# A change to a kernel

A Trainium2 kernel in raw Bass. Each change is traced through the code before it is run; then its result is given, and at the end why.

## The inputs

From the reference program:

~~~python
D_MODEL = 1024
BATCH = 1
SEQ = 256
DEPTH = 1
CHUNK = 64
N_MEM = 256
EPS = 1e-6
SB_HEADS = 8
SB_HEAD_DIM = 64
SB_WIDTH = SB_HEADS * SB_HEAD_DIM
SB_Q_BLOCK = 128
GDN_HEADS = 4
GDN_HEAD_DIM = 128
GDN_WIDTH = GDN_HEADS * GDN_HEAD_DIM
CONV_WIDTH = 4
X_HEADS = 4
X_HEAD_DIM = D_MODEL // X_HEADS
PEER_HEADS = 8
PEER_KEYS = 128
PEER_EXPERTS = PEER_KEYS * PEER_KEYS
PEER_TOPK = 16
PEER_QDIM = 256
PEER_TOKEN_BLOCK = 128
IN_SPLIT_SIZES = (SB_WIDTH, SB_WIDTH, SB_WIDTH, GDN_WIDTH, GDN_WIDTH, GDN_WIDTH, GDN_WIDTH,
                  GDN_HEADS, GDN_HEADS, D_MODEL, D_MODEL)
IN_COLS = 3 * SB_WIDTH + 4 * GDN_WIDTH + 2 * GDN_HEADS + 2 * D_MODEL
DEPTH_2 = 2
D_FF = 2816
NSA_HEADS = 8
NSA_KV_GROUPS = 2
HEAD_DIM = 64
NSA_WIDTH = NSA_HEADS * HEAD_DIM
KV_WIDTH = NSA_KV_GROUPS * HEAD_DIM
CMP_BLOCK = 32
CMP_STRIDE = 16
CMP_HIDDEN = 128
SLC_BLOCK = 64
RATIO = SLC_BLOCK // CMP_STRIDE
SLC_TOP_N = 16
WINDOW = 512
Q_BLOCK = 128
FORCE_BONUS = 1e4
CONV_K = 3
def setup_inputs(seed=0):
    out = dict(first_inputs(seed))
    for name, value in second_inputs(seed + 1).items():
        if name != "x":
            out[name + "_2"] = value
    return out
def setup_inputs(seed=0):
    import zlib
    import numpy as np
    out = dict(_drawn_inputs(seed))
    spreads = {}
    factors = {'g_cross': 3.41,
     'l0_cmp_pe_k_2': 8.0,
     'l1_ffn1_post_g_2': 2.889,
     'l1_w_dec1_2': 8.0,
     'l1_w_dec2_2': 8.0,
     'l1_k_k_2': 2.915,
     'l1_lnx_b_2': 5.228,
     'l1_ffn2_pre_g_2': 3.286,
     'l1_ffn2_post_g_2': 4.484}
    for name, (base, spread) in spreads.items():
        noise = np.random.default_rng([zlib.crc32(name.encode()), seed]).standard_normal(out[name].shape)
        drawn = base * np.exp(spread * noise) if base else spread * noise
        out[name] = __import__('jax').numpy.asarray(drawn.astype(out[name].dtype))
    for name, factor in factors.items():
        out[name] = (out[name] * factor).astype(out[name].dtype)
    return out
~~~

## The kernel

This version passes the check below. Parts that the changes do not touch are left out, as marked.

~~~python
from contextlib import ExitStack
import numpy as np
import concourse.bass as bass
from concourse import mybir
F32 = mybir.dt.float32
F32R = mybir.dt.float32r
U32 = mybir.dt.uint32
ACT = mybir.ActivationFunctionType
ALU = mybir.AluOpType
AX = mybir.AxisListType
P = 128
D = 1024
T = 256
# ... lines 14 to 32 left out
RW_HEADS, RW_DIM = 16, 64
# ... lines 34 to 73 left out
def const_tiles():
# ... lines 75 to 94 left out
    heads = 4 * (s // 64) + np.arange(4)[None, :]
    misc[:, QUERY_SCALE:QUERY_SCALE + 4] = NSA_DIM ** -0.5 * 2.0 ** (heads + 1)
# ... lines 97 to 100 left out
class Signals:
    def __init__(self, bank):
        self.bank, self.names = bank, {}
    def __getitem__(self, name):
        if name not in self.names:
            self.names[name] = self.bank[len(self.names)]
# ... lines 107 to 114 left out
        self.engine, self.semaphore, self.count = engine, semaphore, 0
# ... lines 116 to 210 left out
        self.ps = ctx.enter_context(nc.psum_tensor("ps", [P, 8, 512], F32))
# ... lines 212 to 244 left out
    S, stale = k.stage()
# ... lines 246 to 293 left out
def keep_warm(k, pe, n, bank):
    for _ in range(n):
        pe.matmul(k.ps[:, bank, 0:T], k.const("identity"), k.consts[:, 0:2, :].rearrange("p a n -> p (a n)"),
                  start=True, stop=True)
class LateBranch:
# ... lines 299 to 303 left out
    def second(self, q):
        pair = slice(2 * q, 2 * q + 2)
# ... lines 306 to 331 left out
def feature_tiles(k, pe, bank, moving, tiles):
    for t in range(KT):
        last = product(pe, k.ps[:, bank, 0:T], tiles[:, t, :], moving[:, t, :], start=t == 0, stop=t == KT - 1)
    last.then_inc(k.w.used, 1)
def project_residual(k, parts, gain, after, next_moving, make, tokens=None):
    S, stale = k.stage()
# ... lines 338 to 422 left out
class NsaHeads:
# ... lines 424 to 446 left out
    def at(self, i):
        h, tb = self.items[i]
        g = h // NSA_REP
        return h, tb, g, h % NSA_REP, P * (tb + 1), slice(64 * g, 64 * g + 64), slice(P * tb, P * tb + P)
# ... lines 451 to 464 left out
    def tensor(self, pe, S):
# ... lines 466 to 505 left out
        def cmp_scores(j):
            pe.wait_ge(S["copied"], self.ring(self.QUERIES + max(j, 1)) + 1)
            for tb in range(TB):
                for g in range(NSA_GROUPS):
                    half, at = slice(64 * g, 64 * g + 64), 16 * (NSA_REP * tb + j)
# ... lines 511 to 530 left out
        def outputs(i):
# ... lines 532 to 542 left out
            pe.matmul(out, m["vc"][:, j, half], self.c_t[:, NSA_GROUPS * tb + g, :], start=False, stop=True)\
              .then_inc(S["outputs_ready"], 1)
# ... lines 545 to 586 left out
    def scalar(self, act, S):
# ... lines 588 to 597 left out
        def tile_high(j):
            act.wait_ge(S["outputs_ready"], 4 * j + 4)
# ... lines 600 to 636 left out
        for i in range(self.N):
            tb = self.at(i)[1]
            act.wait_ge(S["transposed"], i + 1)
            if i >= 4:
                act.wait_ge(S["outputs_ready"], i - 3)
# ... lines 642 to 653 left out
    def vector(self, v, S, own):
# ... lines 655 to 690 left out
        def compressed_shifted():
# ... lines 692 to 705 left out
            for tb in range(TB):
                at = slice(NSA_HEADS * tb, NSA_HEADS * tb + NSA_HEADS)
# ... lines 708 to 730 left out
        def block_tokens(kv, g):
            taps = m["cmp_in"][:, kv, g, :].rearrange("p (n s) -> p s n", s=TAPS)
            for a in range(2):
                half = slice(64 * a, 64 * a + 64)
# ... lines 735 to 757 left out
        for i in range(NSA_CHUNKS):
# ... lines 759 to 785 left out
            if i == self.COMPRESSED:
                v.wait_ge(S["keys_ready"], 1)
                for g in range(NSA_GROUPS):
                    half = slice(64 * g, 64 * g + 64)
# ... lines 790 to 819 left out
class RwkvNorm:
# ... lines 821 to 823 left out
    def __init__(self, k, ctx, m, parts):
        self.k, self.m, self.parts = k, m, parts
        sb = lambda name, *shape: k.sbuf(ctx, name, *shape)
        self.squares, self.spread = sb("head_squares", KT, T), sb("spread", RW_HEADS, RW_DIM)
# ... lines 828 to 832 left out
    def bank(self, q):
        return self.k.ps[:, q, :].rearrange("p (k n) -> p k n", k=2)
    def tensor(self, pe, S):
# ... lines 836 to 849 left out
        for t in range(KT):
            last = pe.matmul(k.ps[:, 4 + t // 2, T * (t % 2):T * (t % 2) + T],
                             self.spread[0:RW_HEADS, 2 * t:2 * t + 2, :].rearrange("p h n -> p (h n)"),
# ... lines 853 to 857 left out
    def scalar(self, act, S):
        k, m, y, norm = self.k, self.m, self.k.xn, self.norm
        for q in range(4):
            pair = slice(2 * q, 2 * q + 2)
            act.wait_ge(S["centred"], q + 1)
            act.activation(self.squares[:, pair, :], self.bank(q), ACT.Square).then_inc(S["head_squares"], 1)
# ... lines 864 to 869 left out
        for q in range(4):
            pair = slice(2 * q, 2 * q + 2)
            act.wait_ge(S["gated"], q + 1)
            act.activation(self.parts.high[:, pair, :], y[:, pair, :], ACT.Copy).then_inc(S["high_ready"], 1)
    def vector(self, v, S, own):
# ... lines 875 to 877 left out
        own.did(make_spread(k, v, self.spread))
# ... lines 879 to 881 left out
        def scaled(q):
            v.wait_ge(S["spread_out"], q + 1)
            for t in (2 * q, 2 * q + 1):
                own.did(v.tensor_scalar(y[:, t, :], self.bank(q)[:, t % 2, :], k.column("l1_lnx_g_2", t), None, ALU.mult))
            own.settle()
            pair = slice(2 * q, 2 * q + 2)
            v.tensor_tensor(y[:, pair, :], y[:, pair, :], self.bank(4 + q), ALU.mult).then_inc(S["scaled"], 1)
        def gated(q):
            pair = slice(2 * q, 2 * q + 2)
# ... lines 891 to 895 left out
        def low(q):
            pair = slice(2 * q, 2 * q + 2)
# ... lines 898 to 913 left out
    S, stale = k.stage()
# ... lines 915 to 981 left out
def project_in(k, m, mem, mem_parts):
    S, stale = k.stage()
# ... lines 984 to 995 left out
    with k.nc.Block() as block:
# ... lines 997 to 1004 left out
        def _(pe):
            keep_warm(k, pe, 3, 4)
            first_three = [k.w.arrived(pe) for _ in range(3)]
            for t in range(KT):
                pe.wait_ge(S["parts_ready"], t + 1)
                for bank, tiles in enumerate(first_three):
                    last = product(pe, k.ps[:, bank, 0:T], tiles[:, t, :], m["parts"][:, t, :], start=t == 0,
# ... lines 1012 to 1045 left out
        def _(v):
# ... lines 1047 to 1089 left out
            def mem_norm(i):
# ... lines 1091 to 1099 left out
                if i in MEM_REST:
                    q = MEM_REST[i]
                    pair = slice(2 * q, 2 * q + 2)
# ... lines 1103 to 1136 left out
        def _(act):
# ... lines 1138 to 1142 left out
            for i in range(COPIED):
# ... lines 1144 to 1148 left out
                if i == MEM_SQUARES:
                    act.wait_ge(k.consts_loaded, 32)
                    for half in range(2):
                        part = slice(4 * half, 4 * half + 4)
# ... lines 1153 to 1157 left out
                if i in MEM_ROUND:
                    q = MEM_ROUND[i]
                    pair = slice(2 * q, 2 * q + 2)
# ... lines 1161 to 1199 left out
def stick_breaking(k, m):
    S, stale = k.stage()
    H, SEG, SKEW = SB_HEADS, 3 * P, 3
    first = k.w.taken
    with ExitStack() as ctx:
# ... lines 1205 to 1209 left out
        def half(h):
            return slice(64 * (h % 2), 64 * (h % 2) + 64)
# ... lines 1212 to 1310 left out
HALVES = (slice(0, 64), slice(64, 128))
# ... lines 1312 to 1322 left out
def invert_tensor(k, pe, S, lt, x, u, pc, groups):
# ... lines 1324 to 1341 left out
    for i in range(n):
# ... lines 1343 to 1348 left out
        for h in range(size):
            if level < LEVELS - 1:
                for q, part in enumerate(HALVES):
                    at = slice(64 * h + 32 * q, 64 * h + 32 * q + 32)
                    pe.matmul(k.ps[part, 3 * (i % 2) + 1, at], u[:, g, h, part], block_columns(pc[:, i % 2, h, :], level, 0),
                              start=True, stop=True)
                for q, part in enumerate(HALVES):
                    at = slice(64 * h + 32 * q, 64 * h + 32 * q + 32)
# ... lines 1357 to 1368 left out
def clear_updates(k, v, own, size):
    for bank in (1, 4):
        own.did(v.memset(k.ps[:, bank:bank + 2, 0:64 * size], 0.0))
# ... lines 1372 to 1378 left out
def invert_vector(k, v, S, x, u, pc, groups, negative=False):
# ... lines 1380 to 1392 left out
    for i in range(n):
        g, level = i % groups, 1 + i // groups
        if i + 1 < n:
            mask_product(i + 1)
        v.wait_ge(S["updates_ready"], i + 1)
        if level < LEVELS - 1:
            for odd, (dst, bank) in enumerate(((x, 1), (u, 2))):
                part = level_columns(dst[:, g, :, :], level, odd)
                src = k.ps[:, 3 * (i % 2) + bank, 0:64 * size].rearrange("p (h n b) -> p h n b", h=size, b=1 << level)
                last = v.tensor_tensor(part, part, src, ALU.add if negative else ALU.subtract)
        else:
            last = v.tensor_scalar(u[0:64, g, :, 64:128], k.ps[0:64, 3 * (i % 2) + 2, 0:64 * size]
                                   .rearrange("p (h n) -> p h n", n=64), 1.0 if negative else -1.0, None, ALU.mult)
        last.then_inc(S["inverse_updated"], 1)
def four(ap):
    return ap.rearrange("p (h n) -> p h n", h=4)
def gdn_chunks(k, m):
    S, stale = k.stage()
    H = GDN_HEADS
    q, kk, vv = (lambda h: m["qkv"][:, h, :]), (lambda h: m["qkv"][:, 4 + h, :]), (lambda h: m["qkv"][:, 8 + h, :])
    with ExitStack() as ctx:
        sb = lambda name, *shape: k.sbuf(ctx, name, *shape)
        wide_g, wide_b = sb("wide_g", 2, H, P), sb("wide_beta", 2, H, P)
        sums = sb("gc_columns", 2, H)
        edge = sb("exp_gc_columns", 2, H)
        decay = sb("decay_t", 2, H, P)
        grown = sb("exp_gc_rows", H, P)
        tail, bias = sb("exp_to_end_columns", 2, H), sb("not_upto", P)
        lt, qk_t = sb("lt", 2, H, P), sb("qk_t", 2, H, P)
        x, pc = sb("inverse", 4, 2, P), sb("product", 2, 2, 64)
        inverse_t = sb("inverse_t", 2, H, P)
        groups_of_two = lambda tile: tile[:, :, :, :].rearrange("p t (a b) n -> p (t a) b n", b=2)
        u, lt_groups = groups_of_two(inverse_t), groups_of_two(lt)
        k_beta, v_beta, k_dec = sb("k_beta", 2, H, P), sb("v_beta", 2, H, P), sb("k_dec", 2, H, P)
        w_t, uu = sb("w_t", H, P), sb("u", 2, H, P)
        q_dec = sb("q_dec", H, P)
        state = m["spare"][:, 0:2, :].rearrange("p k n -> p (k n)").rearrange("p (h n) -> p h n", h=H)
        with k.nc.Block() as block:
            @block.sync
            def _(sp):
                clear(sp, stale)
            @block.tensor
            def _(pe):
                def transposes(tb, bank):
                    tok = slice(P * tb, P * tb + P)
                    for h in range(H):
                        cols = slice(P * h, P * h + P)
                        pe.transpose(k.ps[:, bank, cols], kk(h)[:, tok], k.const("identity"))
                        last = pe.transpose(k.ps[:, bank + 1, cols], vv(h)[:, tok], k.const("identity"))
                    last.then_inc(S["tokens_ready"], 1)
                for tb in range(TB):
                    pe.matmul(k.ps[:, 5, 2 * H * tb:2 * H * tb + H], k.const("upto"), m["decay"][:, 1, tb, :],
                              start=True, stop=True)
                    last = pe.matmul(k.ps[:, 5, 2 * H * tb + H:2 * H * tb + 2 * H], k.const("ones"), m["decay"][:, 1, tb, :],
                                     start=True, stop=True)
                last.then_inc(S["sums_ready"], 1)
                transposes(0, 6)
                for tb, (bank_k, bank_qk) in enumerate(((2, 3), (4, 5))):
                    tok = slice(P * tb, P * tb + P)
                    if tb:
                        pe.wait_ge(S["sums_out"], 2)
                    for h in range(H):
                        cols = slice(P * h, P * h + P)
                        pe.matmul(k.ps[:, bank_k, cols], kk(h)[:, tok], kk(h)[:, tok], start=True, stop=True)
                        pe.matmul(k.ps[:, bank_qk, cols], kk(h)[:, tok], q(h)[:, tok], start=True, stop=True)
                    pe.wait_ge(S["wide"], tb + 1)
                    if tb:
                        pe.wait_ge(S["tokens_out"], 1)
                    for h in range(H):
                        cols = slice(P * h, P * h + P)
                        pe.matmul(k.ps[:, 6 * tb, cols], wide_g[:, tb, h, :], k.const("upto"), start=True, stop=True)
                        last = pe.matmul(k.ps[:, 6 * tb + 1, cols], wide_b[:, tb, h, :], k.const("identity"),
                                         start=True, stop=True)
                    last.then_inc(S["scores_ready"], 1)
                pe.wait_ge(S["scores_read"], 1)
                transposes(1, 1)
                keep_warm(k, pe, 3, 0)
                start_tensor(k, pe, S, u, (0, 1))
                pe.wait_ge(S["grown"], 1)
                keep_warm(k, pe, 6, 6)
                start_tensor(k, pe, S, u, (2, 3))
# ... lines 1474 to 1501 stand in the diff
                    act.wait_ge(S["log_decay"], tb + 1)
                    act.activation(decay[:, tb, :, :], decay[:, tb, :, :], ACT.Exp).then_inc(S["decays"], 1)
                def tokens(tb, bank):
                    act.wait_ge(S["tokens_ready"], tb + 1)
                    for h in range(H):
                        cols = slice(P * h, P * h + P)
                        act.activation(k_beta[:, tb, h, :], k.ps[:, bank, cols], ACT.Copy, scale=edge[:, tb, h:h + 1])
                        act.activation(k_dec[:, tb, h, :], k.ps[:, bank, cols], ACT.Copy, scale=tail[:, tb, h:h + 1])
                        last = act.activation(v_beta[:, tb, h, :], k.ps[:, bank + 1, cols], ACT.Copy,
                                              scale=m["beta"][:, tb, h:h + 1])
                    last.then_inc(S["tokens_out"], 1)
                act.wait_ge(S["sums_out"], 1)
                act.activation(edge[:, :, :], sums[:, :, :], ACT.Exp).then_inc(S["edges"], 1)
                act.wait_ge(S["sums_out"], 3)
                act.activation(tail[:, :, :], tail[:, :, :], ACT.Exp).then_inc(S["tails"], 1)
                act.wait_ge(S["edges_scaled"], 1)
                act.wait_ge(S["tails"], 1)
                tokens(0, 6)
                decays(0)
                decays(1)
                act.activation(grown[:, :, :], four(k.ps[:, 6, :]), ACT.Exp).then_inc(S["grown"], 1)
                invert_scalar(k, act, S, x, (0, 1))
                tokens(1, 1)
                invert_scalar(k, act, S, x, (2, 3))
                for half in range(2):
# ... lines 1527 to 1540 stand in the diff
                def wide(tb):
                    for h in range(H):
                        v.tensor_scalar(wide_g[:, tb, h, :], k.const("ones"), m["decay"][:, 1, tb, h:h + 1],
                                        None, ALU.mult)
                        last = v.tensor_scalar(wide_b[:, tb, h, :], k.const("ones"),
                                               m["beta"][:, tb, h:h + 1], None, ALU.mult)
                    last.then_inc(S["wide"], 1)
                def log_decay(tb):
                    v.wait_ge(S["scores_ready"], tb + 1)
                    for h in range(H):
                        last = v.scalar_tensor_tensor(decay[:, tb, h, :], k.ps[:, 6 * tb, P * h:P * h + P], sums[:, tb, h:h + 1],
                                                      bias[:, :], ALU.subtract, ALU.add)
                    last.then_inc(S["log_decay"], 1)
                def scores(tb):
                    v.wait_ge(S["decays"], tb + 1)
                    own.did(v.tensor_tensor(lt[:, tb, :, :], four(k.ps[:, 2 + 2 * tb, :]), decay[:, tb, :, :], ALU.mult))
                    v.tensor_tensor(qk_t[:, tb, :, :], four(k.ps[:, 3 + 2 * tb, :]), decay[:, tb, :, :], ALU.mult)
                    own.settle()
                    v.tensor_tensor(lt[:, tb, :, :], lt[:, tb, :, :], four(k.ps[:, 6 * tb + 1, :]), ALU.mult)\
                     .then_inc(S["scores_read"], 1)
                both = k.ps[:, 5, 0:4 * H].rearrange("p (t c h) -> p t c h", t=TB, c=2)
                v.wait_ge(S["sums_ready"], 1)
                v.tensor_copy(sums[:, :, :], both[:, :, 0, :]).then_inc(S["sums_out"], 1)
                own.did(v.tensor_scalar(bias[:, :], k.const("upto"), -1.0, -NEG, ALU.add, ALU.mult))
                v.wait_ge(S["sums_out"], 1)
                v.tensor_copy(tail[:, :, :], both[:, :, 1, :]).then_inc(S["sums_out"], 1)
                wide(0)
                v.wait_ge(S["sums_out"], 2)
                v.tensor_tensor(tail[:, :, :], tail[:, :, :], sums[:, :, :], ALU.subtract).then_inc(S["sums_out"], 1)
                v.wait_ge(S["edges"], 1)
                v.tensor_tensor(edge[:, :, :], edge[:, :, :], m["beta"][:, :, :], ALU.mult).then_inc(S["edges_scaled"], 1)
                wide(1)
                own.settle()
                log_decay(0)
                scores(0)
                log_decay(1)
                for tb in range(TB):
                    if tb:
                        scores(1)
                    v.wait_ge(S["scores_read"], tb + 1)
                    level0(k, v, own, S, lt_groups, u, 2 * tb)
                    level0(k, v, own, S, lt_groups, u, 2 * tb + 1)
                v.wait_ge(S["tokens_out"], TB)
                clear_updates(k, v, own, 2)
                v.wait_ge(S["grown"], 1)
                v.tensor_tensor(q_dec[:, :, :], m["qkv"][:, 0:4, P:T], grown[:, :, :], ALU.mult)
                invert_vector(k, v, S, x, u, pc, 4)
                for half in range(2):
                    pair = slice(2 * half, 2 * half + 2)
# ... lines 1590 to 1598 stand in the diff
        self.k, self.m, self.merged, self.first = k, m, merged, k.w.taken
        sb, H = (lambda name, *shape: k.sbuf(ctx, name, *shape)), GDN_HEADS
        self.part, self.squares = sb("gated", 2, 2, T), sb("head_squares", H, T)
        self.norm, self.spread, self.select = sb("norms", 2, T), sb("spread", H, P), sb("select", 2 * H - 1)
        self.table_load = sb("table_load", 1)
    def load(self, sp):
        self.k.w.load_ahead(sp, self.first, KT)
    def tensor(self, pe, S):
        k, m, H = self.k, self.m, GDN_HEADS
        def branch(i, tiles, b, t):
            return product(pe, k.ps[:, i % 4, T * b:T * b + T], tiles[:, 4 * b + t, :], m["parts"][:, 4 * b + t, :],
                           start=t == 0, stop=t == 3)
        first_three = [k.w.arrived(pe) for _ in range(3)]
        for i, tiles in enumerate(first_three):
            for t in range(4):
                branch(i, tiles, 0, t)
            if i == 0:
                pe.wait_ge(S["select_ready"], 1)
                for h in range(H):
                    pe.wait_ge(S["head_squares"], h // 2 + 1)
                    last = pe.matmul(k.ps[0:H, 6, 0:T], self.select[:, H - 1 - h:2 * H - 1 - h], self.squares[:, h, :],
                                     start=h == 0, stop=h == H - 1)
                last.then_inc(S["head_sums"], 1)
        pe.wait_ge(S["inverses"], 1)
        for h in range(H):
            last = pe.matmul(k.ps[:, 4 + h // 2, T * (h % 2):T * (h % 2) + T], self.spread[0:H, h, :], self.norm[0:H, 1, :],
                             start=True, stop=True)
            if h % 2:
                last.then_inc(S["spread_out"], 1)
        fourth = k.w.arrived(pe)
        for t in range(4):
            branch(3, fourth, 0, t)
        keep_warm(k, pe, 1, 7)
        for t in range(4):
            pe.wait_ge(S["gated_low"], t + 1)
            for i, tiles in enumerate(first_three):
                last = branch(i, tiles, 1, t)
                if t == 3:
                    last.then_inc(k.w.used, 1)
        for i in range(3, KT):
            if i >= 4:
                pe.wait_ge(S["tile_gated"], i - 3)
            tiles = fourth if i == 3 else k.w.arrived(pe)
            for b in range(1 if i == 3 else 0, 2):
                for t in range(4):
                    last = branch(i, tiles, b, t)
            last.then_inc(k.w.used, 1)
    def vector(self, v, S, own):
        k, m, o, H, merged, first = self.k, self.m, self.m["o_gdn"], GDN_HEADS, self.merged, self.first
        bank = lambda i: k.ps[:, i % 4, :].rearrange("p (b n) -> p b n", b=2)
        gates = m["gates"][:, :, :].rearrange("p (b i) n -> p b i n", b=2)
        own.did(v.memset(self.select[:, :], 0.0))
        own.did(v.tensor_copy(self.spread[0:H, :, :], k.const("identity")[0:H, 0:H].unsqueeze(2).broadcast_to([H, H, P])))
        own.settle()
        v.memset(self.select[:, H - 1:H], 1.0).then_inc(S["select_ready"], 1)
        k.w.split_low(v, first)
        v.wait_ge(S["head_roots"], 1)
        v.reciprocal(self.norm[0:H, 1, :], self.norm[0:H, 0, :]).then_inc(S["inverses"], 1)
        def scaled(h):
            v.wait_ge(S["spread_out"], h // 2 + 1)
            v.scalar_tensor_tensor(o[:, h, :], o[:, h, :], k.column("gdn_norm_g", 0),
                                   k.ps[:, 4 + h // 2, T * (h % 2):T * (h % 2) + T], ALU.mult, ALU.mult)\
             .then_inc(S["scaled"], 1)
        def gated(h):
            v.wait_ge(S["scaled"], h + 1)
            v.tensor_tensor(o[:, h, :], o[:, h, :], m["z"][:, h, :], ALU.mult).then_inc(S["gated"], 1)
        def low(h):
            v.wait_ge(S["gated_high"], h + 1)
            v.tensor_tensor(m["parts"].low[:, 4 + h, :], o[:, h, :], m["parts"].high[:, 4 + h, :].bitcast(F32),
                            ALU.subtract).then_inc(S["gated_low"], 1)
        scaled(0)
        scaled(1)
        gated(0)
        gated(1)
        low(0)
        scaled(2)
        low(1)
        gated(2)
        scaled(3)
        low(2)
# ... lines 1679 to 1684 left out
        for i in range(KT):
# ... lines 1686 to 1688 left out
            v.tensor_tensor(self.part[:, i % 2, :, :], gates[:, :, i, :], bank(i), ALU.mult).then_inc(S["tile_gated"], 1)
# ... lines 1690 to 1696 left out
    def scalar(self, act, S):
        k, m, o, H, first = self.k, self.m, self.m["o_gdn"], GDN_HEADS, self.first
        for q in range(2):
            pair = slice(2 * q, 2 * q + 2)
# ... lines 1701 to 1714 left out
def token_mixer(k, mem, mem_parts, parts):
    with ExitStack() as ctx:
# ... lines 1717 to 1721 left out
        m |= {"o_sb": m["squares"][:, 0:4, :], "o_gdn": m["squares"][:, 4:8, :]}
# ... lines 1723 to 1736 left out
class CrossHeads:
# ... lines 1738 to 1765 left out
    def tensor(self, pe, S):
# ... lines 1767 to 1789 left out
        def outputs(h):
# ... lines 1791 to 1798 left out
            last.then_inc(S["outputs_ready"], 1)
# ... lines 1800 to 1816 left out
    def scalar(self, act, S):
# ... lines 1818 to 1823 left out
        def highs(h):
            if h == 0:
                act.wait_ge(k.w.used, self.first + self.chunks)
            act.wait_ge(S["outputs_ready"], h + 1)
# ... lines 1828 to 1912 left out
        H, K = PEER_HEADS, TOPK
# ... lines 1914 to 1925 left out
def peer_experts(k, ctx, parts, keys, last_rows):
    S, stale = k.stage()
# ... lines 1928 to 1943 left out
    row_of = lambda bank: k.ps[:, bank:bank + 2, :].rearrange("p b n -> p (b n)")
# ... lines 1945 to 1951 left out
    with k.nc.Block() as block:
# ... lines 1953 to 1960 left out
        def _(pe):
# ... lines 1962 to 2008 left out
            def sum_squares(tb, half):
                pe.wait_ge(S["x_squares"], 2 * tb + half + 1)
                for t in range(4 * half, 4 * half + 4):
                    pe.matmul(k.ps[:, X_SUM, P * tb:P * tb + P], k.const("ones"), x_squares[:, t, tb, :],
                              start=t == 0, stop=t == KT - 1, skip_group_check=tb == 1)
# ... lines 2014 to 2032 left out
        def _(act):
# ... lines 2034 to 2088 left out
            def total_out(tb):
                for half in range(2):
# ... lines 2091 to 2094 left out
                    at = slice(512 * half, 512 * half + 512)
# ... lines 2096 to 2137 left out
        def _(v):
# ... lines 2139 to 2231 left out
            def add_features(tb):
                for half in range(2):
                    v.wait_ge(S["features_ready"], 2 * tb + half + 1)
                    part = k.x[:, 4 * half:4 * half + 4, P * tb:P * tb + P]
                    v.tensor_tensor(part, part, four(k.ps[:, 4 + 2 * tb + half, :]), ALU.add)\
# ... lines 2237 to 2285 left out
def late_parts_tensor(k, pe, S, parts, squares, sum_bank, joint=3, warm=3):
# ... lines 2287 to 2293 left out
    for t in range(KT):
# ... lines 2295 to 2298 left out
        if t == KT - 1:
            pe.wait_ge(S["parts_ready"], t + 1)
            for bank, tiles in enumerate(first_tiles):
                product(pe, k.ps[:, bank, 0:T], tiles[:, t, :], parts[:, t, :], start=False, stop=True)\
                    .then_inc(k.w.used, 1)
        else:
            pe.wait_ge(S["high_ready"], t + 1)
            for bank, tiles in enumerate(first_tiles):
                pe.matmul(k.ps[:, bank, 0:T], tiles.high[:, t, :], parts.high[:, t, :], start=t == 0, stop=False)
                pe.matmul(k.ps[:, bank, 0:T], tiles.low[:, t, :], parts.high[:, t, :], start=False, stop=False)
            pe.wait_ge(S["parts_ready"], t + 1)
            for bank, tiles in enumerate(first_tiles):
                pe.matmul(k.ps[:, bank, 0:T], tiles.high[:, t, :], parts.low[:, t, :], start=False, stop=False)
# ... lines 2312 to 2331 left out
def ffn(k, name, final=None):
    S, stale = k.stage()
# ... lines 2334 to 2339 left out
    with ExitStack() as ctx:
# ... lines 2341 to 2349 left out
        with k.nc.Block() as block:
# ... lines 2351 to 2355 left out
            def _(pe):
                def ones_sum(bank, tiles, start, stop):
                    for i in range(tiles.shape[1]):
                        last = pe.matmul(k.ps[:, bank, 0:T], k.const("ones"), tiles[:, i, :], start=start and i == 0,
                                         stop=stop and i == tiles.shape[1] - 1)
                    return last
                def down(f):
# ... lines 2363 to 2365 left out
                    for o in range(KT):
                        for n, (w, m) in enumerate(((tiles.high, moving.high), (tiles.high, moving.low),
                                                    (tiles.low, moving.high))):
                            last = pe.matmul(acc[:, o, :], w[:, o, :], m, start=f == n == 0 and o % 2 == 0,
                                             stop=f == FT - 1 and n == 2, skip_group_check=True)
# ... lines 2371 to 2373 left out
                if final:
                    keep_warm(k, pe, 2, 3)
                    pe.wait_ge(S["last_squares"], 1)
                    for t in range(4):
                        last = pe.matmul(k.ps[:, X_SUM, P:T], k.const("ones"), last_squares[:, t, :], start=False,
                                         stop=t == 3, skip_group_check=True)
# ... lines 2380 to 2495 left out
            def _(pool):
                if final:
                    pool.wait_ge(S["own_scale"], 1)
                    for q in range(4):
                        pair = slice(2 * q, 2 * q + 2)
# ... lines 2501 to 2547 left out
def make_spread(k, v, spread):
    return v.tensor_copy(spread[0:RW_HEADS, :, :], k.const("identity")[0:RW_HEADS, 0:RW_HEADS].unsqueeze(2)
                         .broadcast_to([RW_HEADS, RW_HEADS, RW_DIM]))
def rwkv_project(k, m):
    S, stale = k.stage()
# ... lines 2553 to 2560 left out
    pair = lambda q: slice(2 * q, 2 * q + 2)
    c3 = lambda ap: ap.rearrange("p (b n) -> p b n", b=TB)
    c4 = lambda ap: ap.rearrange("p k (b n) -> p k b n", b=TB)
    with ExitStack() as ctx:
# ... lines 2565 to 2570 left out
        rows = slice(0, LORA), slice(0, GATE_LORA), slice(LORA, 2 * LORA)
# ... lines 2572 to 2579 left out
        spread = w_g[:, :].rearrange("p (h n) -> p h n", n=RW_DIM)
# ... lines 2581 to 2586 left out
        two = lambda bank: k.ps[:, bank, :].rearrange("p (k n) -> p k n", k=2)
        moving = lambda c: mix[c // KT % 2]
        with k.nc.Block() as block:
# ... lines 2590 to 2597 left out
            def _(pe):
# ... lines 2599 to 2635 left out
                def spread_pair(q):
# ... lines 2637 to 2639 left out
                    for t in (2 * q, 2 * q + 1):
                        last = pe.matmul(k.ps[:, SPREAD, T * (t % 2):T * (t % 2) + T],
                                         spread[0:H2, 2 * t:2 * t + 2, :].rearrange("p h n -> p (h n)"),
# ... lines 2643 to 2786 left out
            def _(v):
# ... lines 2788 to 2817 left out
                def scans(tiles):
                    for t in tiles:
                        for b in (slice(0, P), slice(P, T)):
# ... lines 2821 to 2906 left out
                for c in range(END):
# ... lines 2908 to 2933 left out
                    if c == 12:
                        v.wait_ge(S["lora_out"], 2 * KT)
                        own.did(make_spread(k, v, spread))
# ... lines 2937 to 2982 left out
def rwkv_chunks(k, m):
    with ExitStack() as ctx:
        sb = lambda name, *shape: k.sbuf(ctx, name, *shape)
        m["inverse"], m["inverse_t"] = sb("inverse", 4, 4, P), sb("inverse_t", 4, 4, P)
# ... lines 2987 to 2990 left out
        m["state"] = sb("rwkv_state", KT, 2 * RW_DIM)
# ... lines 2992 to 2994 left out
def rwkv_chunk(k, m, tb):
    S, stale = k.stage()
    H, W, GROUPS = RW_HEADS, RW_DIM, 4
    BANKS = (0, 3, 6, 7)
    tok = slice(P * tb, P * tb + P)
    sc, x, u = m["scores"], m["inverse"], m["inverse_t"]
    lt = sc[:, :, 0, :].rearrange("p (g h) n -> p g h n", h=4)
    half = lambda h: slice(64 * (h % 2), 64 * (h % 2) + 64)
    last_level = GROUPS * (LEVELS - 2)
    right = lambda h: k.ps[:, 6 + h // 8, W * (h % 8):W * (h % 8) + W]
    solved = lambda g: k.ps[:, (6, 7, 0, 3)[g], 0:T]
    outputs = lambda g: k.ps[:, (1, 4, 2, 5)[g], 0:T]
    with k.nc.Block() as block:
# ... lines 3008 to 3011 left out
        def _(pe):
# ... lines 3013 to 3023 left out
            for j in range(KT):
                pair = k.ps[:, 6 + j // 4, P * (j % 4):P * (j % 4) + P]
                if tb:
                    pe.matmul(pair, m["ar"][:, j, tb, 0, :], m["state"][:, j, :], start=True, stop=False,
                              skip_group_check=True)
                for h in (2 * j, 2 * j + 1):
                    for part in HALVES:
                        last = pe.matmul(right(h)[part, :], sc[:, h, 2, part], m["v_tok"][:, tb, W * h:W * h + W],
                                         start=tb == 0, stop=True, skip_group_check=True)
# ... lines 3033 to 3035 left out
            for j in range(KT):
                pair = k.ps[:, 6 + j // 4, P * (j % 4):P * (j % 4) + P]
                if tb:
                    pe.matmul(pair, m["state"][:, j, :], m["ar"][:, j, tb, 1, :], start=True, stop=False,
                              skip_group_check=True)
                for h in (2 * j, 2 * j + 1):
                    last = pe.matmul(pair[half(h), :], m["v_tok"][:, tb, W * h:W * h + W], sc[:, h, 3, :],
                                     start=tb == 0, stop=True, skip_group_check=True)
# ... lines 3044 to 3046 left out
            for g in range(GROUPS):
                pe.wait_ge(S["inverse_updated"], last_level + g + 1)
                for h in range(4 * g, 4 * g + 4):
                    for part in HALVES:
                        last = pe.matmul(solved(g)[part, W * (h % 4):W * (h % 4) + W], u[:, g, h % 4, part],
                                         m["rhs"][:, h, :], start=True, stop=True)
                last.then_inc(S["x_ready"], 1)
            for g in range(GROUPS):
# ... lines 3055 to 3059 left out
                last.then_inc(S["outputs_ready"], 1)
            if tb == 0:
# ... lines 3062 to 3066 left out
                last.then_inc(S["state_ready"], 1)
        @block.scalar
        def _(act):
# ... lines 3070 to 3080 left out
            for i in range(2):
                last = act.activation(m["values"][:, 4 * i:4 * i + 4, :], four(k.ps[:, 6 + i, :]), ACT.Copy)
            last.then_inc(S["values_out"], 1)
            for g in range(GROUPS):
                act.wait_ge(S["x_ready"], g + 1)
                act.activation(m["x"][:, 4 * g:4 * g + 4, :].rearrange("p h n -> p (h n)"),
                               solved(g), ACT.Copy).then_inc(S["x_out"], 1)
        @block.gpsimd
        def _(pool):
            for g in range(GROUPS):
                pool.tensor_copy(u[:, g, :, :], over(k.const("identity"), 4)).then_inc(S["identities"], 1)
            if tb == 0:
                pool.memset(m["state"][:, :, :], 0.0).then_inc(S["state_cleared"], 1)
        @block.vector
        def _(v):
            own = Steps(v, S["vector_steps"])
            clear_updates(k, v, own, 4)
            for h in range(H):
# ... lines 3099 to 3101 left out
                v.copy_predicated(sc[:, h, :, :], m["quad_mask"][:, 0:4, :].bitcast(U32), four(k.ps[:, BANKS[h % 4], :]))\
# ... lines 3103 to 3111 left out
            for g in range(GROUPS):
                v.wait_ge(S["outputs_ready"], g + 1)
                v.tensor_tensor(k.xn[:, 2 * g:2 * g + 2, tok], m["values"][:, 2 * g:2 * g + 2, :],
                                outputs(g).rearrange("p (j n) -> p j n", j=2), ALU.add)
            if tb == 0:
                v.wait_ge(S["state_ready"], 1)
                v.wait_ge(S["state_cleared"], 1)
                for q, part in enumerate(HALVES):
                    v.tensor_tensor(m["state"][part, :, 64 * q:64 * q + 64],
                                    k.ps[part, 6, :].rearrange("p (k n) -> p k n", n=W),
                                    m["carry"][part, :].unsqueeze(2).broadcast_to([64, KT, W]), ALU.mult)
def store_output(k):
    S, stale = k.stage()
    with k.nc.Block() as block:
        @block.sync
        def _(sp):
            clear(sp, stale)
            for q in range(4):
                pair = slice(2 * q, 2 * q + 2)
# ... lines 3131 to 3139 left out
def build(nc, dram):
    with ExitStack() as ctx:
        k = Kernel(nc, ctx, dram)
        with ExitStack() as until_peer:
            mem_parts = k.pair(until_peer, "moving_mem", KT, T)
            with ExitStack() as early:
# ... lines 3146 to 3148 left out
                subkeys = k.sbuf(until_peer, "subkeys", 2 * PEER_HEADS, PEER_KEYS, side="right")
                last_rows = k.sbuf(until_peer, "v_rows_early", EARLY_CHUNKS, D, side="right")
# ... lines 3151 to 3244 left out
~~~

## The check

Each version is built for the chip and then run in the instruction-level simulator with its race detector on. The run must end, and the outputs must be finite and agree with the reference within bounds. A version can fail by a data race, a semaphore race, a deadlock, NaN or inf, wrong values, a read of memory that it has not written, or a refusal by the build. The simulator fills memory that was never written with NaN and refuses most reads of bytes that still belong to an earlier tile.

## Change 1, to the kernel above

~~~diff
--- before.py
+++ after.py
@@ -1474,28 +1474,22 @@
                 keep_warm(k, pe, 3, 6)
                 invert_tensor(k, pe, S, lt_groups, x, u, pc, 4)
                 pe.wait_ge(S["inverse_updated"], 4 * (LEVELS - 1))
-                for h in range(H):
-                    cols = slice(P * h, P * h + P)
-                    pe.matmul(k.ps[:, 0, cols], inverse_t[:, 0, h, :], v_beta[:, 0, h, :], start=True, stop=True)
-                    pe.matmul(k.ps[:, 1, cols], inverse_t[:, 1, h, :], v_beta[:, 1, h, :], start=True, stop=True)
-                    last = pe.matmul(k.ps[:, 2, cols], k_beta[:, 1, h, :], inverse_t[:, 1, h, :], start=True, stop=True)
-                last.then_inc(S["solved"], 1)
+                def heads(bank, left, right, start=True, stop=True):
+                    for h in range(H):
+                        last = pe.matmul(k.ps[:, bank, P * h:P * h + P], left[:, h, :], right[:, h, :], start=start, stop=stop,
+                                         skip_group_check=not (start and stop))
+                    return last
+                heads(0, inverse_t[:, 0, :, :], v_beta[:, 0, :, :]).then_inc(S["solved"], 1)
+                heads(2, k_beta[:, 1, :, :], inverse_t[:, 1, :, :]).then_inc(S["solved"], 1)
+                heads(1, inverse_t[:, 1, :, :], v_beta[:, 1, :, :]).then_inc(S["solved"], 1)
                 pe.wait_ge(S["solution_out"], 1)
-                for h in range(H):
-                    cols = slice(P * h, P * h + P)
-                    pe.matmul(k.ps[:, 3, cols], uu[:, 0, h, :], qk_t[:, 0, h, :], start=True, stop=True)
-                    last = pe.matmul(k.ps[:, 4, cols], k_dec[:, 0, h, :], uu[:, 0, h, :], start=True, stop=True)
-                last.then_inc(S["state_ready"], 1)
+                heads(4, k_dec[:, 0, :, :], uu[:, 0, :, :]).then_inc(S["state_ready"], 1)
+                heads(3, uu[:, 0, :, :], qk_t[:, 0, :, :]).then_inc(S["first_outputs"], 1)
                 pe.wait_ge(S["state_out"], 1)
-                for h in range(H):
-                    last = pe.matmul(k.ps[:, 5, P * h:P * h + P], w_t[:, h, :], state[:, h, :], start=True, stop=True)
-                last.then_inc(S["recalled"], 1)
+                heads(5, w_t, state).then_inc(S["recalled"], 1)
+                heads(6, state, q_dec, stop=False)
                 pe.wait_ge(S["corrected"], 1)
-                for h in range(H):
-                    cols = slice(P * h, P * h + P)
-                    pe.matmul(k.ps[:, 6, cols], state[:, h, :], q_dec[:, h, :], start=True, stop=False)
-                    last = pe.matmul(k.ps[:, 6, cols], uu[:, 1, h, :], qk_t[:, 1, h, :], start=False, stop=True)
-                last.then_inc(S["outputs_ready"], 1)
+                heads(6, uu[:, 1, :, :], qk_t[:, 1, :, :], start=False).then_inc(S["outputs_ready"], 1)
             @block.scalar
             def _(act):
                 def decays(tb):
@@ -1527,14 +1521,15 @@
                     act.activation(m["parts"].high[:, 2 * half:2 * half + 2, :], m["o_sb"][:, 2 * half:2 * half + 2, :], ACT.Copy)\
                        .then_inc(S["sb_high"], 1)
                 act.wait_ge(S["solved"], 1)
-                act.activation(uu[:, 0, :, :], four(k.ps[:, 0, :]), ACT.Copy)
-                act.activation(uu[:, 1, :, :], four(k.ps[:, 1, :]), ACT.Copy)
-                act.activation(w_t[:, :, :], four(k.ps[:, 2, :]), ACT.Copy).then_inc(S["solution_out"], 1)
+                act.activation(uu[:, 0, :, :], four(k.ps[:, 0, :]), ACT.Copy).then_inc(S["solution_out"], 1)
+                act.wait_ge(S["solved"], 2)
+                act.activation(w_t[:, :, :], four(k.ps[:, 2, :]), ACT.Copy)
                 act.wait_ge(S["state_ready"], 1)
                 act.activation(state[:, :, :], four(k.ps[:, 4, :]), ACT.Copy).then_inc(S["state_out"], 1)
+                act.wait_ge(S["first_outputs"], 1)
                 act.activation(m["o_gdn"][:, :, 0:P], four(k.ps[:, 3, :]), ACT.Copy)
                 act.wait_ge(S["outputs_ready"], 1)
-                act.activation(m["o_gdn"][:, :, P:T], four(k.ps[:, 6, :]), ACT.Copy)
+                act.activation(m["o_gdn"][:, 0:2, P:T], four(k.ps[:, 6, :])[:, 0:2, :], ACT.Copy)
             @block.vector
             def _(v):
                 own = Steps(v, S["vector_steps"])
@@ -1590,9 +1585,14 @@
                     v.wait_ge(S["sb_high"], half + 1)
                     v.tensor_tensor(m["parts"].low[:, pair, :], m["o_sb"][:, pair, :], m["parts"].high[:, pair, :].bitcast(F32),
                                     ALU.subtract)
+                v.wait_ge(S["solved"], 3)
+                v.tensor_copy(uu[:, 1, :, :], four(k.ps[:, 1, :])).then_inc(S["second_out"], 1)
+                v.wait_ge(S["second_out"], 1)
                 v.wait_ge(S["recalled"], 1)
                 v.tensor_tensor(uu[:, 1, :, :], uu[:, 1, :, :], four(k.ps[:, 5, :]), ALU.subtract)\
                  .then_inc(S["corrected"], 1)
+                v.wait_ge(S["outputs_ready"], 1)
+                v.tensor_copy(m["o_gdn"][:, 2:4, P:T], four(k.ps[:, 6, :])[:, 2:4, :])
 class MergedBranches:
     chunks = KT
     def __init__(self, k, ctx, m, merged):
~~~

### Trace

1. The diff, hunk by hunk.
 - Tensor, helper: `heads(bank, left, right, start, stop)` issues H = 4 matmuls into one PSUM bank, columns 128h to 128h+127. It sets `skip_group_check` when start or stop is off.
 - Tensor, solve: banks 0, 2 and 1 in that order, each with its own `solved` increment (3 in all, formerly 1).
 - Tensor, state: bank 4 increments `state_ready`, then bank 3 increments the new `first_outputs`.
 - Tensor, tail: bank 5 `recalled`; bank 6 gets four `state`×`q_dec` products before the wait on `corrected` and four `uu`×`qk_t` products after it.
 - Scalar: `uu[:, 0]` after `solved` 1 with `solution_out`; `w_t` after `solved` 2, no increment; a wait on `first_outputs`; the last copy covers heads 0:2 only.
 - Vector: `uu[:, 1]` copied from bank 1 after `solved` 3, new `second_out`; a final copy of bank 6, heads 2:4.

2. Solve counts. `heads(0, ...)` raises `solved` to 1, `heads(2, ...)` to 2 and `heads(1, ...)` to 3. All come from TensorE, and the Trainium skill's "TensorE: Matmul & The Clock Gate" says matmuls start and complete in program order. So 1 means bank 0 is complete, 2 adds bank 2, 3 adds bank 1. The scalar waits of 1 and 2 and the vector wait of 3 match the banks they read. While ScalarE reads bank 0, TensorE writes bank 2 or 1; while VectorE reads bank 1, ScalarE reads bank 2 or 4. These banks are distinct.

3. Does anything from the inversion still use banks 0 to 2? TensorE first passes `pe.wait_ge(S["inverse_updated"], 4 * (LEVELS - 1))`, the retained wait. The visible vector reads of `k.ps[..., 3 * (i % 2) + 2, ...]` at the last level carry those increments. The scalar body of the inversion is left out, but its place ahead of this wait is unchanged.

4. `uu[:, 0]`. The scalar activation writes it and increments `solution_out`. TensorE waits for 1, then `heads(4, k_dec[:, 0, :, :], uu[:, 0, :, :])` and `heads(3, uu[:, 0, :, :], ...)` read it. The removed dependence on `w_t` and `uu[:, 1]` does not matter here, since neither is read in these eight matmuls. Closed.

5. `w_t` has lost its increment. Is it written before `heads(5, w_t, state)`? ScalarE writes `w_t`, then waits for `state_ready`, then writes `state` with `state_out`. TensorE waits for `state_out` 1. The engine is a strict FIFO, and the later activation's completion covers the earlier one, so both operands are written. Bank 4, read for `state`, was completed at `state_ready`; bank 3 is still being written meanwhile, a different bank.

6. `m["o_gdn"][:, :, 0:P]` reads bank 3. The old increment came after both banks 3 and 4; now bank 3 follows bank 4, and `act.wait_ge(S["first_outputs"], 1)` supplies the missing order. Closed.

7. `uu[:, 1]`. VectorE copies it, increments `second_out`, waits for 1, waits for `recalled`, then subtracts bank 5 in place and increments `corrected`. The same-engine read-after-write has its semaphore. TensorE reads `uu[:, 1]` only in the second `heads(6, ...)`, after `corrected`. Operands are fp32 with one PSUM input each, legal for VectorE. No cycle arises: `solved` 3 needs nothing from VectorE after the inversion, and `recalled` needs `state_out`, which needs only ScalarE and `state_ready`.

8. `q_dec` is now read before `corrected`. VectorE writes it before `invert_vector(...)`, and TensorE waited for all the `inverse_updated` increments, which VectorE makes later in its FIFO. `state` is covered by `state_out`. Bank 6 was last read by ScalarE for `grown`, which TensorE waited on before `keep_warm(k, pe, 6, 6)`. The early products read written operands.

9. What do the written bits of bank 6 hold? Formerly each head ran `start=True, stop=False` and then immediately `start=False, stop=True` on the same columns. Now all four starts come first:
 - h = 0: start clears the bits of bank 6 and sets columns 0–127.
 - h = 1: start clears the whole bank again, columns 0–127 included, and sets 128–255.
 - h = 2: clears again, sets 256–383.
 - h = 3: clears again, sets 384–511.
 Each output covers all 128 partitions, so all four quadrants are involved. The Trainium skill's "PSUM — Partial Sum Buffer" says that a first matmul clears the bits of the whole 2 KiB bank on the quadrants it writes, without clearing the data, and that a later matmul without that flag overwrites where the bit is clear.

10. The second call, `heads(6, uu[:, 1, :, :], qk_t[:, 1, :, :], start=False)`:
 - h = 0, columns 0–127: bit clear, so `uu`×`qk_t` overwrites `state`×`q_dec`.
 - h = 1 and h = 2: the same overwrite.
 - h = 3, columns 384–511: bit set, so the sum is right.
 Could the group check object? `skip_group_check=not (start and stop)` is True for both calls, so the group check is switched off. The values stay finite: heads 0, 1 and 2 of tokens 128–255 lose the whole `state`×`q_dec` term. The unchanged `down` code starts only at `o % 2 == 0` for tile pairs, which agrees with one start per bank when groups stay open together.

11. The last copies. ScalarE reads bank 6 columns 0–255 and VectorE reads columns 256–511, both after `outputs_ready` 1, with nothing between them. Destinations are disjoint heads of `o_gdn`, so no bytes conflict. The same PSUM page warns that two engines reading one bank and quadrant at once collide on the chip, disjoint columns included. This is a real hazard, and the two reads are released by the same increment. Whether the race detector counts two reads of disjoint bytes is not settled by the printed lines; the written-bit behaviour is followed by the simulator as stated.

12. Does the lost term matter numerically? `state` is the result of the first 128 tokens, and `q_dec` scales the second half's queries by `grown`. Early tokens of the second chunk have the least decay, so the lost term is largest there. The later head normalisation does not restore a missing vector. Three of four heads are wrong.

13. Weighing. Certain on every schedule: bank 6 accumulates only for head 3, which gives finite wrong values. Second: the unordered ScalarE and VectorE reads of bank 6, which would be reported earlier, as a bank conflict, if read against read is checked. The other new waits and counts close. The forecast is wrong values, with the bank conflict as the main alternative.

Verdict before the run: it gives wrong values (chance of passing: 4 in 100).

### Result

The version failed with a data race.

~~~text
PsumBankConflict: PSUM bank conflict (core 0): Activation READ(ps) and the earlier DVE READ(ps) both use PSUM bank 6, partitions 0-31, and nothing orders them: the earlier instruction is DVE instruction #324 and engine Activation is only synchronized with DVE instructions through #323.
Prior Instruction I-3065 : DVE TensorCopy wait:S[stage1_22]>=1 out=[dt.float32@squares_and_outputs_20_set+1664:[[2048, 128], [256, 2], [1, 128]]] in=[dt.float32@ps_set+3328:[[4096, 128], [1, 256]]] 
Current Instruction I-2848 : ACT Activation wait:S[stage1_22]>=1 out=[dt.float32@squares_and_outputs_20_set+1152:[[2048, 128], [256, 2], [1, 128]]] in=[dt.float32@ps_set+3072:[[4096, 128], [1, 256]], 0, 1, 0] func=ActivationFunctionType.Copy 
~~~

## Trying a fix

Step 11 names it: ScalarE at `ps`+3072 and VectorE at +3328 read columns 0 and 256 of bank 6, both released by `S[stage1_22]>=1`. Separate banks keep both copies parallel. Steps 9 and 10 name a second fault, hidden here: `start` may stand only once per bank.

~~~diff
--- before.py
+++ after.py
@@ -1480,4 +1480,9 @@
                                          skip_group_check=not (start and stop))
                     return last
+                def second_outputs(left, right, first):
+                    for h in range(H):
+                        last = pe.matmul(k.ps[:, 6 + h // 2, P * (h % 2):P * (h % 2) + P], left[:, h, :], right[:, h, :],
+                                         start=first and h % 2 == 0, stop=not first, skip_group_check=True)
+                    return last
                 heads(0, inverse_t[:, 0, :, :], v_beta[:, 0, :, :]).then_inc(S["solved"], 1)
                 heads(2, k_beta[:, 1, :, :], inverse_t[:, 1, :, :]).then_inc(S["solved"], 1)
@@ -1488,7 +1493,7 @@
                 pe.wait_ge(S["state_out"], 1)
                 heads(5, w_t, state).then_inc(S["recalled"], 1)
-                heads(6, state, q_dec, stop=False)
+                second_outputs(state, q_dec, True)
                 pe.wait_ge(S["corrected"], 1)
-                heads(6, uu[:, 1, :, :], qk_t[:, 1, :, :], start=False).then_inc(S["outputs_ready"], 1)
+                second_outputs(uu[:, 1, :, :], qk_t[:, 1, :, :], False).then_inc(S["outputs_ready"], 1)
             @block.scalar
             def _(act):
@@ -1593,5 +1598,5 @@
                  .then_inc(S["corrected"], 1)
                 v.wait_ge(S["outputs_ready"], 1)
-                v.tensor_copy(m["o_gdn"][:, 2:4, P:T], four(k.ps[:, 6, :])[:, 2:4, :])
+                v.tensor_copy(m["o_gdn"][:, 2:4, P:T], four(k.ps[:, 7, :])[:, 0:2, :])
 class MergedBranches:
     chunks = KT
~~~

ScalarE reads heads 0 and 1 from bank 6, VectorE heads 2 and 3 from bank 7. One start clears each bank; its second head finds clear bits and overwrites, and the later products then accumulate in all four heads. The new risk is bank 7: its printed reads in `scores(1)` precede the `inverse_updated` counts TensorE awaits, while left-out inversion helpers likely finish earlier too. No semaphore count changes, so passing is likely. Chance of passing: 90 in 100.

The patched version passed the check.

The run confirms that the check accepts banks 6 and 7 with the values in bounds; it was not run on a chip. Both faults are cured and both overlaps kept, at the price of bank 7. No run tested the start flags alone. "`start` may stand only once per bank" is too wide: `heads(0, ...)` starts four times safely, since nothing accumulates there. That the left-out inversion helpers finish with bank 7 earlier was a guess.

## Why change 1 failed

The rule comes from the message and from the Trainium skill's "PSUM — Partial Sum Buffer": two engines may not use one bank and quadrant at once, reads against reads and disjoint columns included. Before the change, one scalar instruction copied all of the second-half outputs out of bank 6, so those outputs had no second reader. The fault is real on a chip, wherever the two reads overlap in time: that page reports the collision error and wrong data for colliding reads.

The second fault, which no run showed, falls under the same page's rule that a start clears the whole bank's bits. Before the change each head's second product followed its start at once, ahead of the next head's start.

The trace in hindsight. Step 11 found the two reads, the shared release and the page's warning, then left the matter open: "Whether the race detector counts two reads of disjoint bytes is not settled by the printed lines". The page counts reads against reads at disjoint columns as a collision, and the run shows that the check reports them.

Step 13 then ranked wrongly. It called only the accumulation fault "Certain on every schedule", although the missing order between the two reads also holds on every schedule. It said that the conflict would be reported earlier if reads against reads are checked, and still forecast wrong values. The bits are lost without an error and would show only in a comparison of outputs, while a conflict stops the run at the access.

Steps 9 and 10 recount the bits correctly, and the patched version does not have that fault. Step 2 omits banks 0 and 3 from ScalarE's possible reads beside VectorE's read of bank 1, which changes nothing.

To carry over. When one engine's PSUM copy is split between ScalarE and VectorE, check that the halves lie in different banks or quadrants, or that a semaphore orders them; disjoint columns of one bank still conflict. Rank such a conflict ahead of a silent accumulation fault, which shows only when outputs are compared.
